# A change to a kernel

A Trainium2 kernel in raw Bass. Each change is traced through the code before it is run; then its result is given, and at the end why.

## The inputs

From the reference program:

~~~python
D_MODEL = 2048
BATCH = 1
SEQ = 256
DEPTH = 1
GDN_HEADS = 8
GDN_HEAD_DIM = 128
GDN_WIDTH = GDN_HEADS * GDN_HEAD_DIM
GDN_CONV = 4
GDN_CHUNK = 64
MOBA_HEADS = 8
MOBA_HEAD_DIM = 128
MOBA_WIDTH = MOBA_HEADS * MOBA_HEAD_DIM
MOBA_BLOCK = 256
MOBA_TOPK = 3
MOBA_QBLOCK = 64
ROPE_THETA = 500000.0
ROPE_DIM = MOBA_HEAD_DIM // 4
D_FF = 5632
FFN_CONV = 3
NORM_EPS = 1e-6
NEG_INF = -1e30
IN_SPLITS = (3 * GDN_WIDTH, GDN_HEADS, GDN_HEADS, GDN_WIDTH, 3 * MOBA_WIDTH, D_MODEL, D_MODEL)
IN_DIM = sum(IN_SPLITS)
DEPTH_2 = 2
D_MIX = D_MODEL
HEAD_DIM = 128
N_HEADS_A = 8
N_HEADS_B = 8
D_A = N_HEADS_A * HEAD_DIM
D_B = N_HEADS_B * HEAD_DIM
IDX_HEADS = 16
IDX_DIM = 64
TOPK_MAX = 256
Q_BLOCK = 128
RET_CHUNK = 128
N_BUCKETS = 32
MAX_EXACT = 16
MAX_DISTANCE = 128
ROPE_BASE = 10000.0
EPS = 1e-6
IN_SIZES = (D_A, HEAD_DIM, HEAD_DIM, D_A, IDX_HEADS * IDX_DIM, IDX_DIM, IDX_HEADS, D_B, D_B, D_B, D_B)
_drawn_inputs = setup_inputs
def setup_inputs(seed=0):
    out = dict(first_inputs(seed))
    for name, value in second_inputs(seed + 1).items():
        if name != "x":
            out[name + "_2"] = value
    return out
def setup_inputs(seed=0):
    import zlib
    import numpy as np
    out = dict(_drawn_inputs(seed))
    spreads = {}
    factors = {'ln1': 4.019,
     'gdn_norm': 7.1,
     'ln2': 3.595,
     'ffn_conv_bias': 6.709,
     'b_mod_2': 2.699,
     'q_norm_gain_2': 8.0,
     'k_norm_gain_2': 8.0,
     'ret_norm_gain_2': 5.429,
     'rel_bias_2': 4.74}
    for name, (base, spread) in spreads.items():
        noise = np.random.default_rng([zlib.crc32(name.encode()), seed]).standard_normal(out[name].shape)
        drawn = base * np.exp(spread * noise) if base else spread * noise
        out[name] = jnp.asarray(drawn.astype(out[name].dtype))
    for name, factor in factors.items():
        out[name] = (out[name] * factor).astype(out[name].dtype)
    return out
~~~

## The kernel

This version passes the check below. Parts that the changes do not touch are left out, as marked.

~~~python
import math
from contextlib import ExitStack
import concourse.bass as bass
from concourse import mybir
import numpy as np
F32 = mybir.dt.float32
BF16 = mybir.dt.bfloat16
F32R = mybir.dt.float32r
I32 = mybir.dt.int32
ALU = mybir.AluOpType
ACT = mybir.ActivationFunctionType
AX = mybir.AxisListType.X
ADD, SUB, MUL, MAX, MIN = ALU.add, ALU.subtract, ALU.mult, ALU.max, ALU.min
D = 2048
S = 256
KT = D // 128
# ... lines 17 to 26 left out
SPL = 128.0
# ... lines 28 to 33 left out
C_INV1, C_INV2, C_SG1, C_SG2, C_THR, NCONST = 928, 929, 930, 931, 932, 936
# ... lines 35 to 72 left out
    for hh in range(8):
# ... lines 74 to 83 left out
        self.sem, self.by, self.n, self.at, self.rehearsal = sem, by, 0, {}, True
    def begin(self):
        self.n, self.rehearsal = 0, False
    def step(self, *event):
        self.n += self.by
        self.at[event] = self.n
        return self.sem, self.by
    def after(self, *event):
        return self.sem, self.at.get(event, 1) if self.rehearsal else self.at[event]
class Slot:
    def __init__(self, at, landed=None, last=10 ** 6):
        self.at, self.landed, self.last, self.users = at, landed, last, []
# ... lines 96 to 98 left out
class Job:
    def __init__(self, kind, *at):
        self.kind, self.at, self.buf, self.hold = kind, at, {}, {}
        self.ps = self.block = self.half = None
    def now(self):
        j = Job(self.kind, *self.at)
        j.buf, j.hold, j.ps, j.block, j.half = dict(self.buf), dict(self.hold), self.ps, self.block, self.half
        return j
def mid(a, n):
    return a.unsqueeze(1).to_broadcast([a.shape[0], n, a.shape[1]])
def rep(a, n):
    return a.unsqueeze(2).to_broadcast([a.shape[0], a.shape[1], n])
# ... lines 111 to 115 left out
        program(nc, t, out, ctx)
PAUSES = {
    "xpose": (2, 1, 1), "setup": (2, 1, 1, 1, 1), "rope": (0, 2, 1), "moba": (1, 1, 1, 4, 2, 1, 1),
    "bd": (0, 3, 1), "convq": (0, 1, 1, 3, 2, 1), "convk": (0, 1, 1, 3, 2, 1), "convv": (0, 1, 1),
    "z": (0, 1), "gdn": (2, 1, 1, 1, 2) + 14 * (1,) + (1, 1, 1, 1, 1, 4, 1, 1), "merge": (0, 0, 1, 1),
# ... lines 121 to 134 stand in the diff
    "bd": ["", "", "+b -b@bd_dve.gcn"],
    "convq": ["", "", "+z", "", "+b", "-b@conv_act.root", "-z@conv_dve.inv"],
    "convv": ["", "", "+z", "-z@conv_dve.silu"],
    "z": ["+s", "-s@z_dve.silu"],
    "gdn": ["", "+a +b -a@gdn_dve.gl -b@gdn_act.br", "", "+a +b -a@gdn_dve.at3 -b@gdn_dve.qk3",
# ... lines 140 to 164 left out
def program(nc, t, out, ctx):
# ... lines 166 to 168 left out
    def signal(name, by=1):
        SG_[name] = Signal(ctx.enter_context(nc.semaphore(name)), by)
        return SG_[name]
# ... lines 172 to 176 left out
    bank = [ctx.enter_context(nc.psum_tensor(f"ps{i}", [128, 512], F32)) for i in range(8)]
    ring, ringr = twice("ring", [128, R1, CH])
    w1 = sb("w1", [128, R2, CH], F32R)
    X, XR = twice("X", [128, 2, D])
    hh, hhi = twice("hh", [128, KT, S])
    hlo = sb("hlo", [128, KT, S], F32R)
    cst = sb("cst", [128, NCONST])
# ... lines 184 to 202 left out
    ident = cst[:, C_ID:C_ID + 128]
# ... lines 204 to 210 left out
    flat2 = lambda v: v.rearrange("p a s -> p (a s)")
    pair = lambda v: v.rearrange("p (h s) -> p h s", h=2)
    ssq, ssf = sm[:, 0:8], sm[:, 352:360]
    rst, rs2 = sm[:, 8:12], sm[:, 360:364]
    eps_c, eps4_c, eps512_c, eps128_c = (sm[:, i:i + 1] for i in (12, 13, 14, 15))
    bd, gd, bet, gcn = two(sm[:, 16:48]), two(sm[:, 48:64]), two(sm[:, 64:80]), two(sm[:, 80:96])
# ... lines 217 to 224 left out
    gsp, shp = sm[:, 464:480], sm[:, 480:496]
    GQ, GK, GV = carve(0, 8, S), carve(2048, 8, S), carve(4096, 8, S)
    MQ, MK, MV = carve(6144, 8, S), carve(8192, 8, S), carve(10240, 2, GW)
# ... lines 228 to 276 left out
    def col(name, i):
        return VT[:, vec[name] + i:vec[name] + i + 1]
    def cols(name, i, n):
        return VT[:, vec[name] + i:vec[name] + i + n]
    in_x = [signal(f"in_x{i}", 16) for i in range(2)]
    in_const, in_vec0, in_vec, in_rows = (signal(f"in_{n}", 16) for n in ("const", "vec0", "vec", "rows"))
    own = [Slot((ring[:, i, :], ringr[:, i, :]), signal(f"in_ring{i}", 16)) for i in range(R1)]
    own_w1 = [Slot(w1[:, i, :]) for i in range(R2)]
    in_gate = [signal(f"in_gate{i}", 16) for i in range(2)]
    in_x2 = [signal(f"in_again{i}", 16) for i in range(2)]
    in_final, in_bias, in_decay, stored = (signal(n, 16) for n in ("in_final_norm", "in_bias", "in_decay", "stored"))
    in_lent = [signal(f"in_lent{i}", 16) for i in range(NLENT)]
    w1_done, w2_done, gemm = signal("w1_done"), signal("w2_done"), signal("gemm_done")
    mod_dve, modend_pe, modend_dve = signal("mod_dve"), signal("modend_pe"), signal("modend_dve")
# ... lines 291 to 297 stand in the diff
    moba_pe, moba_act, moba_dve = (signal(f"moba_{n}") for n in ("pe", "act", "dve"))
    bd_pe, bd_act, bd_dve = (signal(f"bd_{n}") for n in ("pe", "act", "dve"))
    conv_pe, conv_act, conv_dve = (signal(f"conv_{n}") for n in ("pe", "act", "dve"))
    z_act, z_dve = signal("z_act"), signal("z_dve")
    gdn_pe, gdn_act, gdn_dve, gdn_pool = (signal(f"gdn_{n}") for n in ("pe", "act", "dve", "pool"))
    gb_act, yb_dve = signal("gb_act"), signal("yb_dve")
    merge_act, merge_dve, merge_pool = (signal(f"merge_{n}") for n in ("act", "dve", "pool"))
    resid_dve, half_dve, down_dve = signal("resid_dve"), signal("half_dve"), signal("down_dve")
    up_act, up_dve, up_pool = (signal(f"up_{n}") for n in ("act", "dve", "pool"))
# ... lines 307 to 318 left out
    chunks, blocks, steps = [], [], []
    def add(w, c0, n, kt, orient, x, kind, at, need=None, dup=False, fresh=False, k0=0):
# ... lines 321 to 329 left out
    short, queue = [], []
# ... lines 331 to 335 left out
    norm_now, mod_uses, modends = [0], [], []
    def event(text, job):
        s, ev = text.split(".")
        return SG_[s], (ev, *job.at)
# ... lines 340 to 345 stand in the diff
            if seg == 0:
                return [("+", "s"), ("+", "b"), ("-", "s", [(norm_pe, ("bc", n))])]
            u = [("+", f"s{2 * seg - 2}")] if seg <= 8 else [("-", "b", [(norm_dve, ("s", n, 14))])]
            return u + ([("-", f"s{2 * seg - 4}", [(lo, ("lo", n, 2 * seg - 4))])] if seg > 1 else [])
        kinds = USES.get(job.kind, ())
        u = []
        for part in (kinds[seg] if seg < len(kinds) else "").split():
            name, _, given = part[1:].partition("@")
            u.append((part[0], name, [event(g, job) for g in given.split("&")] if given else None))
        return u
    def phase(job, seg):
        for sign, name, *given in uses_of(job, seg):
            pool = free_stages if name[0] in "sz" else free_banks
            if sign == "+":
                take(job, name, pool)
            else:
                pool.append((job.buf[name], given[0]))
        steps.append(("phase", job.now(), seg))
    def inline(kind, *at):
        job = Job(kind, *at)
        for seg in range(len(PAUSES.get(kind, ())) + 1):
            phase(job, seg)
    def enqueue(q, jobs, seg=0):
        q.append([[(j, s, (PAUSES[j.kind] + (0,))[s]) for j in jobs
                   for s in range(seg, len(PAUSES[j.kind]) + (j is jobs[-1]))], 0])
    def step_jobs():
        for q, n in ((short, len(short)), (queue, 2)):
            for line in q[:n]:
# ... lines 374 to 376 left out
                if line[0]:
                    job, seg, pause = line[0].pop(0)
# ... lines 379 to 386 left out
        kind, b, k, m = chunks[j]
# ... lines 388 to 401 left out
    def next_split():
        j = at_split[0]
        while j < len(chunks) and chunks[j][0] == "mod":
            j += 1
        while w1_free and w1_free[0][0].last < j:
            w1_free.pop(0)
        return j if w1_free and j < at_send[0] else None
    def ensure(j):
        while at_split[0] <= min(j, len(chunks) - 1):
# ... lines 411 to 418 stand in the diff
            s, after = raw_free.pop(0)
            j = at_send[0]
            if s.last < j:
                continue
# ... lines 423 to 427 left out
        kind, b, k, m = chunks[j]
# ... lines 429 to 449 left out
    def norm(meanwhile=()):
        for line in xlines:
            while line[0]:
                phase(*line[0].pop(0)[:2])
        xlines.clear()
        job = Job("norm", norm_now[0])
        for seg in range(10):
            phase(job, seg)
            if 2 * seg - 2 in meanwhile:
                ensure(meanwhile[2 * seg - 2])
        norm_now[0] += 1
    def evacuate(b):
        kind, at = b["kind"], b["at"]
# ... lines 463 to 477 left out
        for hf, job in enumerate(jobs):
# ... lines 479 to 493 left out
        if kind in ("resid", "down") or (kind == "oevac" and at[0] == 0):
# ... lines 495 to 506 left out
    def run_block(n, b, j):
# ... lines 508 to 510 left out
        b["clear"] = emptied[n % 2]
        while True:
            kind, cb, k0, m = chunks[j]
            if kind == "mod":
                ring_free(j)
# ... lines 516 to 522 stand in the diff
            ring_free(j)
            j += 1
            if k0 + m == b["kt"]:
                break
            step_jobs()
        emptied[n % 2] = evacuate(b)
        step_jobs()
# ... lines 530 to 551 stand in the diff
        add(W1, 4112 + 512 * blk, 512, KT, "CM", "h0", "rope", ("mq", blk), None if blk else [first_norm], fresh=not blk)
        add(W1, 5136 + 512 * blk, 512, KT, "CM", "h0", "rope", ("mk", blk))
        add(W1, 6160 + 512 * blk, 512, KT, "TM", "h0", "mv", (blk,))
    add(W1, 3072, 16, KT, "TM", "h0", "bd", (), [launch(*[Job("moba", hp) for hp in range(4)])])
    def qkv(blk):
        for kind, c0 in (("q", 0), ("k", 1024), ("v", 2048)):
            add(W1, c0 + 512 * blk, 512, KT, "CM", "h0", "conv", (kind, blk))
# ... lines 559 to 673 left out
    for at, c in puts:
        by.setdefault(at, []).append(c)
    chunks[:] = [x for i, c in enumerate(chunks) for x in (*by.get(i, ()), c)]
    for kind, b, k, m in chunks:
# ... lines 678 to 680 left out
    at = 0
    for n, b in enumerate(blocks):
        at = run_block(n, b, at)
    finish_jobs()
    def hold(e, J, *names):
        for name in names:
            for s, ev in J.hold[name]:
                e.wait_ge(*s.after(*ev))
    def st(J, name):
        return stg_buf[J.buf[name]]
    def pb(J, name):
        return bank[J.buf[name]]
    def normed(n):
        return norm_dve.after("lo", n, KT - 2)
    def x_ready(n, i, j):
        if n == 0:
            return in_x[i].after("x")
        return (resid_dve.after("x", i, j), down_dve.after("g", i, j), o_dve.after("x", 0, i, j))[n - 1]
# ... lines 699 to 719 left out
        kind, b, k, m = chunks[j]
# ... lines 721 to 754 left out
    def sync_program(e):
# ... lines 756 to 762 left out
        def loads(J, seg):
            e.dma_start(alog, t["gdn_a_log"].rearrange("a h -> (a h)").partition_broadcast(128)).then_inc(*in_rows.step("alog"))
            e.dma_start(dtb, t["gdn_dt_bias"].rearrange("a h -> (a h)").partition_broadcast(128)).then_inc(*in_rows.step("dtb"))
            e.dma_start(levf, t["cst"][:, C_LEV:NLOAD].rearrange("p (l n) -> p l n", l=7)).then_inc(*in_rows.step("lev"))
            e.dma_start(pos_i, t["positions"].rearrange("a s -> (a s)").partition_broadcast(128)).then_inc(*in_rows.step("all"))
# ... lines 768 to 770 left out
        def send(j):
# ... lines 772 to 776 left out
            c0 = b["c0"]
            for s, ev in held[j]:
                e.wait_ge(*s.after(*ev))
            if b["dup"]:
                h = n // 2
                e.dma_start(dst[:, :, 0:h], src[:, :, c0:c0 + h]).then_inc(*landed.step("half", j))
                e.dma_start(dst[:, :, h:n], src[:, :, c0:c0 + h]).then_inc(*landed.step("w", j))
            else:
                e.dma_start(dst, src[:, :, c0:c0 + n]).then_inc(*landed.step("w", j))
# ... lines 786 to 802 left out
        def bias(J, seg):
            if seg == 0:
# ... lines 805 to 815 left out
                in_bias.at[("all",)] = in_bias.n
        def oevac(J, seg):
            L, i, blk = J.at
            if L == 1:
                e.wait_ge(*o_dve.after("x", 1, i, blk))
# ... lines 821 to 831 stand in the diff
                send(*a)
            elif what == "phase" and a[0].kind in parts:
                parts[a[0].kind](*a)
        e.wait_ge(*stored.after(1, 3))
    def tensor_program(e):
        def fp(o, l, x, start=True, stop=True):
            return mm(e, o, l, x, start, stop)
# ... lines 839 to 865 left out
        def vt_block(J, name, k):
            n = min(128, VROWS - 128 * k)
            hold(e, J, name)
            e.transpose(pb(J, name)[:, 0:n], vst[0:n, k, :], ident[0:n, 0:n]).then_inc(*vt_pe.step(k))
        def vt(J, seg):
            e.wait_ge(*in_const.after("cst"))
            e.wait_ge(*in_vec0.after("all"))
            vt_block(J, "b", 0)
        def setup(J, seg):
            if seg == 1:
                e.wait_ge(*in_vec.after("all"))
# ... lines 877 to 883 left out
        def x_transposed(J, seg):
            n, j = J.at
            if seg in (1, 2):
                name, k = "ab"[seg - 1], 4 * j + 2 * (seg - 1)
                b = pb(J, name)
                hold(e, J, name)
                for i in range(2):
                    if seg == 1:
                        e.wait_ge(*x_ready(n, i, j))
                    for kk in range(2):
                        q = e.transpose(b[:, 256 * kk + 128 * i:256 * kk + 128 * i + 128],
                                        X[:, i, 128 * (k + kk):128 * (k + kk) + 128], ident)
                q.then_inc(*xpose_pe.step(f"t{seg - 1}", n, j))
        def norm(J, seg):
            n, = J.at
            if seg == 0:
                hold(e, J, "b")
                e.wait_ge(*norm_dve.after("dg", n, 1))
# ... lines 902 to 907 stand in the diff
                hold(e, J, "b")
                e.wait_ge(*rope_act.after("copy", name, hp))
                fp(pb(J, "b")[0:32, :], cst[0:32, C_PERM:C_PERM + 32], st(J, "s")[0:32, :]).then_inc(*rope_pe.step("swap", name, hp))
        def attend(J, L0, L1, sig, need):
# ... lines 912 to 920 left out
        def moba(J, seg):
# ... lines 922 to 946 left out
        def bd_job(J, seg):
# ... lines 948 to 951 left out
        def conv(J, seg):
            if seg == 4 and J.at[0] != "v":
                hold(e, J, "b")
                e.wait_ge(*conv_act.after("sq", *J.at))
# ... lines 956 to 1142 left out
        def modend(J, seg):
            if seg == 1:
# ... lines 1145 to 1147 left out
                if blk < 4:
                    for j in range(8):
                        q = fp(pb(J, "b")[:, j:j + 1], macc[:, 128 * j:128 * j + 128], ones[:, 0:1])
                else:
                    fp(pb(J, "b")[:, :], ones, macc[:, 0:512])
# ... lines 1153 to 1160 stand in the diff
            if what == "gemm":
                gemm_part(*a)
            elif what == "phase" and a[0].kind in parts:
                parts[a[0].kind](*a)
    def scalar_program(e):
        def copy(o, i, scale=1.0):
            return e.activation(o, i, ACT.Copy, scale=scale)
        def fn(o, i, f, bias=None, scale=1.0, acc=None):
# ... lines 1169 to 1172 left out
        def split(j):
# ... lines 1174 to 1178 left out
            copy(wslot[j].at[:, 0:n], slot[j].at[0][:, 0:n], scale=SPL).then_inc(*w1_done.step(j))
        def first(o, x):
            return copy(o, x, scale=1.0 / (SPL + 1.0))
        def block_over(J):
            e.wait_ge(*gemm.after(*J.block["end"]))
        def squares(J, seg):
            n, i, j = J.at
            dst = ssf if n == 4 else ssq
            hold(e, J, "s")
            e.wait_ge(*(down_dve.after("x", i, j) if n == 2 else down_dve.after("g", i, j) if n == 4 else x_ready(n, i, j)))
            fn(st(J, "s"), X[:, i, 512 * j:512 * j + 512], ACT.Square,
               acc=dst[:, 4 * i + j:4 * i + j + 1]).then_inc(*sumsq.step("sq", n, i, j))
        def ahead(J, seg):
            e.wait_ge(*eps_set.after("all"))
# ... lines 1193 to 1197 left out
        def vt(J, seg):
            vt_block(J, "b", 0).then_inc(*vt_act.step("copy", 0))
        def rope_table(dve, mine):
            return
        def setup(J, seg):
# ... lines 1203 to 1210 left out
            if seg == 4:
                e.wait_ge(*in_rows.after("all"))
                copy(lev[:, :, :], levf).then_inc(*setup_act.step("lev"))
                e.wait_ge(*setup_act.after("vt5"))
                fn(gsc, cols("c", 0, 16), ACT.Tanh, scale=0.5).then_inc(*setup_act.step("tanh"))
# ... lines 1216 to 1220 left out
        def rope2(J, seg):
            if seg == 1:
                e.wait_ge(*rope2_dve.after("r"))
                fn(cs[:, 1, :], ROPE2W[3], ACT.Sin).then_inc(*rope2_act.step("sin"))
                e.wait_ge(*rope2_dve.after("a"))
                fn(cs[:, 0, :], ROPE2W[1], ACT.Sin).then_inc(*rope2_act.step("cos"))
# ... lines 1227 to 1234 stand in the diff
                fn(rs2[:, 0:2], rs2[:, 0:2], ACT.Sqrt, bias=eps_c, scale=1.0 / D).then_inc(*rstd_act.step("rootf", n))
        def x_transposed(J, seg):
            n, j = J.at
            if seg in (1, 2):
                k = 4 * j + 2 * (seg - 1)
                e.wait_ge(*xpose_pe.after(f"t{seg - 1}", n, j))
                copy(flat2(hh[:, k:k + 2, :]), pb(J, "ab"[seg - 1])[:, :]).then_inc(*xpose_act.step(f"c{seg - 1}", n, j))
        def norm(J, seg):
            n, = J.at
            if 1 <= seg <= 8:
                k = 2 * seg - 2
                s_ = st(J, f"s{k}")
                e.wait_ge(*norm_dve.after("s", n, k))
                if n < 2:
                    first(flat2(hhi[:, k:k + 2, :]), s_).then_inc(*norm_act.step("hi", n, k))
                else:
                    for kk in range(2):
                        c = k + kk
                        fn(hhi[:, c, :], s_[:, 256 * kk:256 * kk + 256], ACT.Identity, bias=shp[:, c:c + 1], scale=gsp[:, c:c + 1])
# ... lines 1254 to 1259 stand in the diff
                block_over(J)
                copy(st(J, "s"), J.ps[J.half][:, :]).then_inc(*rope_act.step("copy", *J.at))
        def mv(J, seg):
            blk, = J.at
# ... lines 1264 to 1279 left out
        def moba(J, seg):
# ... lines 1281 to 1287 left out
            if seg == 4:
                e.wait_ge(*moba_pe.after("pt", hp))
                copy(PT0, pair(pb(J, "c")[:, :])).then_inc(*moba_act.step("pt0", hp))
                copy(PT1, pair(pb(J, "d")[:, 0:256])).then_inc(*moba_act.step("pt1", hp))
            if seg == 5:
# ... lines 1293 to 1296 left out
                first(YBw[0][hp], st(J, "s")).then_inc(*moba_act.step("hi", hp))
        def bd_evac(J, seg):
            if seg == 0:
                block_over(J)
                copy(bd[:, 0, :], J.ps[0][:, 0:16])
                copy(bd[:, 1, :], J.ps[1][:, 0:16]).then_inc(*bd_act.step("copy1"))
            if seg == 1:
                e.wait_ge(*bd_act.after("copy1"))
                fn(bet, bd[:, :, 0:8], ACT.Tanh, scale=0.5).then_inc(*bd_act.step("tanh"))
                e.wait_ge(*bd_dve.after("abs"))
                fn(tB, tB, ACT.Exp, scale=-1.0).then_inc(*bd_act.step("exp"))
# ... lines 1308 to 1310 left out
            if seg == 2:
                e.wait_ge(*bd_dve.after("gcn"))
                fn(eg, gcn, ACT.Exp, scale=-1.0).then_inc(*bd_act.step("eg"))
        def conv(J, seg):
# ... lines 1315 to 1323 left out
            if seg == 2:
                d = {"q": GQ, "k": GK, "v": GV}[kind][:, 2 * hp:2 * hp + 2, :]
                hold(e, J, "z")
                e.wait_ge(*conv_dve.after("conv", *J.at))
                fn(st(J, "z"), flat2(d), ACT.Tanh, scale=0.5).then_inc(*conv_act.step("tanh", *J.at))
# ... lines 1329 to 1332 left out
            if seg == 5 and kind != "v":
                e.wait_ge(*conv_pe.after("sum", *J.at))
                fn(st(J, "z")[:, 0:4], pb(J, "b")[:, 0:4], ACT.Sqrt, bias=eps512_c if kind == "q" else eps4_c,
                   scale=128.0 if kind == "q" else 1.0).then_inc(*conv_act.step("root", *J.at))
# ... lines 1337 to 1450 left out
        def bias(J, seg):
            if seg > 0 and seg % 3 == 0:
                i = seg // 3 - 1
                qt, kb = ((0, 0), (1, 0), (1, 1))[i // 4]
                dst, c0 = B0 if qt == 0 else B1, 128 * kb + 8 * (i % 4)
# ... lines 1456 to 1491 left out
        def qn(J, seg):
            L, hp = J.at
            if seg == 0:
# ... lines 1495 to 1497 left out
                copy(flat2(QA[:, 2 * hp:2 * hp + 2, :]), J.ps[J.half][:, :], scale=col("qn", L)).then_inc(*qn_act.step("copy", L, hp))
            if seg == 3:
                e.wait_ge(*qn_pe.after("sum", L, hp))
                fn(st(J, "s")[:, 0:4], pb(J, "b")[:, 0:4], ACT.Sqrt, bias=eps128_c, scale=128.0).then_inc(*qn_act.step("root", L, hp))
        def sparse(J, seg):
# ... lines 1503 to 1508 left out
            if seg == 4:
                e.wait_ge(*sp_pe.after("pt", L, hp))
                copy(PT0, pair(pb(J, "c")[:, :])).then_inc(*sp_act.step("pt0", L, hp))
                copy(PT1, pair(pb(J, "d")[:, 0:256])).then_inc(*sp_act.step("pt1", L, hp))
            if seg == 5:
                e.wait_ge(*sp_pe.after("pv", L, hp))
                copy(flat2(YAF[:, 2 * hp:2 * hp + 2, :]), pb(J, "f")[:, :]).then_inc(*sp_act.step("out", L, hp))
# ... lines 1516 to 1521 left out
        def retain(J, seg):
# ... lines 1523 to 1533 left out
            if seg == 3:
                mean, var, rs = (ret_sm[hp][:, 4 * i:4 * i + 4] for i in range(3))
                e.wait_ge(*ret_act.after("var", L, hp))
                fn(rs, var, ACT.Sqrt, bias=eps_c, scale=1.0 / 128).then_inc(*ret_act.step("root", L, hp))
# ... lines 1538 to 1542 left out
        def glu(J, seg):
            L, ab, hp = J.at
            if seg == 0:
                hold(e, J, "z")
                block_over(J)
                fn(st(J, "z"), J.ps[J.half][:, :], ACT.Tanh, scale=0.5).then_inc(*glu_act.step("tanh", *J.at))
            if seg == 2:
                e.wait_ge(*glu_pool.after("y", *J.at))
# ... lines 1551 to 1558 stand in the diff
        for what, *a in steps:
            if what == "split":
                split(*a)
            elif what == "phase" and a[0].kind in parts:
                parts[a[0].kind](*a)
    def vector_program(e):
        def tt(o, a, b, op):
            return e.tensor_tensor(o, a, b, op)
        def ts(o, a, s1, op0, s2=None, op1=None):
            if op1 is None:
                return e.tensor_scalar(o, a, s1, None, op0)
            return e.tensor_scalar(o, a, s1, s2, op0, op1)
        def stt(o, a, s, b, op0, op1):
            return e.scalar_tensor_tensor(o, a, s, b, op0, op1)
        def red(o, a, op):
            return e.tensor_reduce(o, a, AX, op)
        def split(j):
# ... lines 1576 to 1578 left out
            stt(rounded[:, 0:n], raw[:, 0:n], SPL + 1.0, wslot[j].at[:, 0:n], MUL, SUB).then_inc(*w2_done.step(j))
        def second(o, x, x1):
            return stt(o, x1, -SPL, x, MUL, ADD)
        def mod_part(j):
# ... lines 1583 to 1587 left out
            for kk in range(m):
                k = k0 + kk
                if k == 0:
# ... lines 1591 to 1593 left out
                    ts(a, w[:, 0, :], c2[:, 0:1], MUL).then_inc(*mod_dve.step("k", L, blk, k))
                else:
                    e.wait_ge(*mod_dve.after("k", L, blk, k - 1))
                    stt(a, w[:, kk, :], c2[:, k:k + 1], a, MUL, ADD).then_inc(*mod_dve.step("k", L, blk, k))
        def modend(J, seg):
# ... lines 1599 to 1610 left out
        def rope_table(sig, act_sig, posint, inv, sgn, work):
# ... lines 1612 to 1614 left out
            ts(a, posf, inv, MUL).then_inc(*sig.step("a0"))
            e.wait_ge(*sig.after("a0"))
            ts(n_, a, 1.0 / (2 * math.pi), MUL, 12582912.0, ADD).then_inc(*sig.step("n0"))
            e.wait_ge(*sig.after("n0"))
            ts(n_, n_, 12582912.0, SUB).then_inc(*sig.step("t0"))
            for i, c in enumerate(TWO_PI):
                e.wait_ge(*sig.after(f"t{i}"))
                stt(r_, n_, -c, r_ if i else a, MUL, ADD).then_inc(*sig.step(f"t{i + 1}"))
            e.wait_ge(*sig.after("t4"))
            ts(r_, r_, math.pi, MIN, -math.pi, MAX).then_inc(*sig.step("r"))
            e.wait_ge(*sig.after("r"))
            ts(a, r_, math.pi / 2, ADD).then_inc(*sig.step("a1"))
            e.wait_ge(*sig.after("a1"))
            ts(n_, a, math.pi, ALU.is_gt, -2 * math.pi, MUL).then_inc(*sig.step("n1"))
# ... lines 1629 to 1631 left out
            ts(a, a, math.pi, MIN, -math.pi, MAX).then_inc(*sig.step("a"))
            e.wait_ge(*act_sig.after("sin"))
            ts(cs[:, 1, :], cs[:, 1, :], sgn, MUL).then_inc(*sig.step("sin"))
        def setup(J, seg):
            if seg == 4:
                e.wait_ge(*setup_act.after("tanh"))
                stt(c2, gsc, 1.0, cols("c", 0, 16), ADD, MUL).then_inc(*setup_dve.step("c2a"))
                e.wait_ge(*setup_dve.after("c2a"))
                ts(c2, c2, 0.5, MUL).then_inc(*setup_dve.step("c2"))
            if seg == 5:
                e.wait_ge(*in_rows.after("all"))
                rope_table(setup_dve, setup_act, pos_i, cst[:, C_INV1:C_INV1 + 1], cst[:, C_SG1:C_SG1 + 1], ROPE1W)
        def rope2(J, seg):
            if seg == 1:
# ... lines 1646 to 1654 stand in the diff
            if n == 2:
                red(rs2[:, 0:2], two(ssf), ADD).then_inc(*rstd_dve.step("f0", n))
                e.wait_ge(*rstd_dve.after("f0", n))
                tt(rs2[:, 0:2], rs2[:, 0:2], rst[:, 2:4], MUL).then_inc(*rstd_dve.step("f1", n))
                e.wait_ge(*rstd_dve.after("f1", n))
                tt(rs2[:, 0:2], rs2[:, 0:2], rst[:, 2:4], MUL).then_inc(*rstd_dve.step("f2", n))
                e.wait_ge(*rstd_act.after("rootf", n))
                e.reciprocal(rs2[:, 2:4], rs2[:, 0:2]).then_inc(*rstd_dve.step("finv", n))
                e.wait_ge(*rstd_dve.after("finv", n))
                e.tensor_copy(rs2[:, 0:2], rst[:, 2:4]).then_inc(*rstd_dve.step("old", n))
                e.wait_ge(*rstd_dve.after("old", n))
                tt(rst[:, 2:4], rst[:, 2:4], rs2[:, 2:4], MUL).then_inc(*rstd_dve.step("both", n))
            if n >= 2:
                L = n - 2
                e.wait_ge(*modend_dve.after("out", L, 3))
                stt(gsc, modcm[:, L, 16:32], 1.0, cols("ng", 16 * L, 16), ADD, MUL).then_inc(*rstd_dve.step("gain0", n))
                e.wait_ge(*rstd_dve.after("gain0", n))
# ... lines 1672 to 1689 stand in the diff
                k = 2 * seg - 2
                s_ = st(J, f"s{k}")
# ... lines 1692 to 1704 stand in the diff
            if seg > 1:
                k = 2 * seg - 4
                e.wait_ge(*norm_act.after("hi", n, k))
                second(flat2(hlo[:, k:k + 2, :]), st(J, f"s{k}"), flat2(hhi[:, k:k + 2, :])).then_inc(*norm_dve.step("lo", n, k))
        def rope(J, seg):
# ... lines 1710 to 1712 left out
            d, s_ = (MQ if name == "mq" else MK)[:, 2 * hp:2 * hp + 2, :], st(J, "s")
            if seg == 1:
# ... lines 1715 to 1717 left out
                tt(d, pair(s_), mid(cs[:, 0, :], 2), MUL).then_inc(*rope_dve.step("cos", name, hp))
            if seg == 2:
# ... lines 1720 to 1722 left out
                tt(z, pair(pb(J, "b")[0:32, :]), mid(cs[0:32, 1, :], 2), MUL).then_inc(*rope_dve.step("sin", name, hp))
                e.wait_ge(*rope_dve.after("sin", name, hp))
                tt(d[0:32, :, :], d[0:32, :, :], z, ADD).then_inc(*rope_dve.step("sum", name, hp))
        def softmax(seg, L0, L1, mcol, rcol, sig, exp_done, scale, at, bias):
            if seg == 0:
                red(mcol[:, 0:2], L0, MAX).then_inc(*sig.step("max0", *at))
                red(mcol[:, 2:4], L1, MAX).then_inc(*sig.step("max1", *at))
                e.wait_ge(*sig.after("max1", *at))
                ts(mcol, mcol, -scale, MUL).then_inc(*sig.step("neg", *at))
# ... lines 1732 to 1734 left out
        def moba(J, seg):
# ... lines 1736 to 1738 left out
            if seg == 0:
# ... lines 1740 to 1742 left out
                tt(L0, pair(pb(J, "a")[:, 0:256]), mid(causal0, 2), ADD).then_inc(*moba_dve.step("m0", hp))
                tt(L1, pair(pb(J, "b")[:, :]), mid(causal, 2), ADD).then_inc(*moba_dve.step("m1", hp))
# ... lines 1745 to 1749 left out
            if seg == 6:
                e.wait_ge(*moba_act.after("hi", hp))
                second(YBw[1][hp], st(J, "s"), YBw[0][hp]).then_inc(*moba_dve.step("lo", hp))
        def bd_job(J, seg):
            if seg == 1:
                e.wait_ge(*bd_act.after("tanh"))
                ts(bet, bet, 1.0, ADD, 0.5, MUL).then_inc(*bd_dve.step("bet"))
                e.wait_ge(*in_rows.after("all"))
                tt(tA, bd[:, :, 8:16], mid(dtb, 2), ADD).then_inc(*bd_dve.step("z"))
                e.wait_ge(*bd_dve.after("z"))
                ts(tB, tA, -1.0, MUL).then_inc(*bd_dve.step("neg"))
# ... lines 1761 to 1763 left out
                ts(tA, tA, 0.0, MAX).then_inc(*bd_dve.step("pos"))
# ... lines 1765 to 1768 left out
                stt(gd, tA, -1.0, mid(alog, 2), MUL, MUL).then_inc(*bd_dve.step("g"))
            if seg == 2:
                e.wait_ge(*bd_pe.after("sum"))
                ts(gcn, two(pb(J, "b")[:, 0:16]), -1.0, MUL).then_inc(*bd_dve.step("gcn"))
                e.wait_ge(*bd_act.after("eg"))
                tt(beg, bet[:, 1, :], eg[:, 1, :], MUL).then_inc(*bd_dve.step("beg"))
        def conv(J, seg):
# ... lines 1776 to 1890 left out
        def merge(J, seg):
            blk, hf = J.at
            if seg == 1:
                s_ = st(J, "s")
# ... lines 1895 to 1901 left out
        def resid(J, seg):
            i, blk = J.at
            xs = X[:, i, 512 * blk:512 * blk + 512]
# ... lines 1905 to 1907 left out
        def half(J, seg):
            i, blk, part = J.at
            xs = X[:, i, 512 * blk:512 * blk + 512]
# ... lines 1911 to 1914 left out
        def down(J, seg):
            i, blk = J.at
            xs = X[:, i, 512 * blk:512 * blk + 512]
# ... lines 1918 to 1966 left out
        def scalex(J, seg):
            if seg < 8:
                i, j = seg // 4, seg % 4
                xs = X[:, i, 512 * j:512 * j + 512]
# ... lines 1971 to 2048 left out
        def rot(J, seg):
            L, name, hp = J.at
            if seg == 1:
# ... lines 2052 to 2060 left out
                tt(d, pair(J.ps[J.half][:, :]), mid(cs[:, 0, :], 2), MUL).then_inc(*rot_dve.step("m", *J.at))
        def retain(J, seg):
# ... lines 2063 to 2066 left out
            s_, t_ = st(J, "s"), st(J, "z")
            mean, var, rs = (ret_sm[hp][:, 4 * i:4 * i + 4] for i in range(3))
            sv = s_.rearrange("p (u d) -> p u d", u=4)
            if seg == 0:
# ... lines 2071 to 2073 left out
                tt(pair(s_), pair(pb(J, "a")[:, :]), DM[:, h0:h0 + 2, 0:256], MUL).then_inc(*ret_dve.step("s0", L, hp))
                tt(pair(t_[:, 0:256]), pair(pb(J, "b")[:, 0:256]), DM[:, h0:h0 + 2, 0:128], MUL).then_inc(*ret_dve.step("s1", L, hp))
            if seg == 2:
                e.wait_ge(*ret_act.after("out", L, hp))
                ts(mean, mean, -1.0 / 128, MUL).then_inc(*ret_dve.step("mean", L, hp))
                e.wait_ge(*ret_dve.after("mean", L, hp))
                tt(sv, sv, rep(mean, 128), ADD).then_inc(*ret_dve.step("x", L, hp))
            if seg == 4:
# ... lines 2082 to 2084 left out
                tt(sv, sv, rep(var, 128), MUL).then_inc(*ret_dve.step("y", L, hp))
        def glu(J, seg):
            L, ab, hp = J.at
            if seg == 0:
                z = st(J, "z")
                e.wait_ge(*glu_act.after("tanh", *J.at))
                stt(z, z, 1.0, J.ps[J.half][:, :], ADD, MUL).then_inc(*glu_dve.step("silu", *J.at))
            if seg == 3:
                e.wait_ge(*glu_act.after("hi", *J.at))
                second(Y2w[ab][1][hp], st(J, "z"), Y2w[ab][0][hp]).then_inc(*glu_dve.step("lo", *J.at))
        def oevac(J, seg):
            L, i, blk = J.at
            xs, s_ = X[:, i, 512 * blk:512 * blk + 512], st(J, "s")
            hold(e, J, "s")
            e.wait_ge(*gemm.after(*J.block["end"]))
            e.wait_ge(*modend_dve.after("out", L, 4 + blk // 2))
            stt(s_, J.ps[i][:, :], 0.5, GB[:, 512 * blk:512 * blk + 512], MUL, MUL).then_inc(*o_dve.step("e", L, i, blk))
            e.wait_ge(*o_dve.after("e", L, i, blk))
            tt(xs, xs, s_, ADD).then_inc(*o_dve.step("x", L, i, blk))
# ... lines 2104 to 2110 stand in the diff
                 "retain": retain, "glu": glu, "oevac": oevac}
        for what, *a in steps:
            if what == "split":
                split(*a)
            elif what == "mod":
                mod_part(*a)
            elif what == "phase" and a[0].kind in parts:
                parts[a[0].kind](*a)
    def pool_program(e):
        def tt(o, a, b, op):
            return e.tensor_tensor(o, a, b, op)
        def gdn(J, seg):
            bt, = J.at
            G = Gdn(bt)
            if seg == 3:
                e.wait_ge(*gdn_dve.after("at3", bt))
                e.wait_ge(*gdn_act.after("br", bt))
                tt(flat2(G.AT), flat2(G.AT), flat2(G.PP), MUL).then_inc(*gdn_pool.step("at", bt))
# ... lines 2129 to 2133 left out
            if seg == 5 or (seg % 2 == 1 and 7 <= seg <= 15):
# ... lines 2135 to 2137 left out
                e.memset(flat2(G.PP), 0.0).then_inc(*gdn_pool.step(f"zero{l}", bt))
# ... lines 2139 to 2142 left out
        def merge(J, seg):
            blk, hf = J.at
            if seg == 1:
                s_, k = st(J, "s"), 4 * blk + 2 * hf
                e.wait_ge(*merge_dve.after("gate", blk, hf))
                e.wait_ge(*yb_dve.after(f"y{hf}", blk))
                tt(s_, s_, flat2(GBT[:, k:k + 2, :]), ADD).then_inc(*merge_pool.step("sum", blk, hf))
        def up(J, seg):
            val, j, hf = J.at
            if seg == 1 and val:
                z = st(J, "z")
                e.wait_ge(*up_dve.after("conv", *J.at))
                e.wait_ge(*up_dve.after("silu", 0, j, hf))
                tt(z, z, flat2(SG[:, 2 * hf:2 * hf + 2, :]), MUL).then_inc(*up_pool.step("mul", *J.at))
        def bias(J, seg):
# ... lines 2158 to 2161 left out
            if seg % 3 == 1 and seg < 37:
# ... lines 2163 to 2166 left out
                tt(REL, mid(PQR[:, 128 * qt:128 * qt + 128], 8),
                   rep(PKC[:, 32 * kb + 8 * jh:32 * kb + 8 * jh + 8], 128), ADD).then_inc(*bias_pool.step(f"rel{i}"))
        def indexer(J, seg):
            L, = J.at
            if 1 <= seg <= 7:
# ... lines 2172 to 2175 left out
                tt(a0, a0, pair(st(J, "s")[:, 0:256]), ADD).then_inc(*idx_pool.step(f"g0{seg}", L))
                tt(a1, a1, pair(st(J, "z")), ADD).then_inc(*idx_pool.step(f"g1{seg}", L))
        def kn(J, seg):
            if seg == 1:
                s_, z = st(J, "s")[:, 0:256], st(J, "z")[:, 0:256]
# ... lines 2181 to 2200 left out
        def glu(J, seg):
            L, ab, hp = J.at
# ... lines 2203 to 2207 left out
        parts = {"gdn": gdn, "merge": merge, "upv": up,
# ... lines 2209 to 2212 left out
    for engine in (sync_program, tensor_program, scalar_program, vector_program, pool_program):
# ... lines 2214 to 2254 left out
~~~

## The check

Each version is built for the chip and then run in the instruction-level simulator with its race detector on. The run must end, and the outputs must be finite and agree with the reference within bounds. A version can fail by a data race, a semaphore race, a deadlock, NaN or inf, wrong values, a read of memory that it has not written, or a refusal by the build. The simulator fills memory that was never written with NaN and refuses most reads of bytes that still belong to an earlier tile.

## Change 1, to the kernel above

~~~diff
--- before.py
+++ after.py
@@ -121,14 +121,15 @@
     "upg": (0, 1, 1), "upv": (0, 1, 1), "bias": (6,) + 12 * (2, 3, 1), "rope2": (12, 1), "modend": (3,),
     "scalex": 8 * (1,), "indexer": 13 * (1,), "kn": (0, 3, 2, 1), "qn": (0, 1, 2, 1),
     "sparse": (1, 1, 1, 4, 2, 1), "rot": (0, 1), "retain": (2, 2, 2, 1, 3, 1, 1), "glu": (0, 1, 1),
+    "first": 9 * (1,),
 }
 USES = {
     "sumsq": ["+s -s@sumsq.sq"],
+    "sumsqd": ["+s -s@rstd_dve.q"],
     "vt": ["+b -b@vt_act.copy"],
     "setup": ["", "+a -a@setup_act.vt1 +b -b@setup_act.vt2", "+a -a@setup_act.vt3 +b -b@setup_act.vt4",
               "+a -a@setup_act.vt5"],
     "xpose": ["", "+a -a@xpose_act.c0", "+b -b@xpose_act.c1"],
-    "xpose0": ["", "+a -a@xpose_dve.c0", "+b -b@xpose_dve.c1"],
     "rope": ["+s", "", "+b +z -b@rope_dve.sin -s@rope_dve.cos&rope_pe.swap -z@rope_dve.sum"],
     "moba": ["+a +b -a@moba_dve.m0 -b@moba_dve.m1", "", "", "+s", "-s@moba_pe.pt +c +d -c@moba_act.pt0 -d@moba_act.pt1",
              "+f -f@moba_act.out +s", "-s@moba_dve.lo"],
@@ -291,7 +292,7 @@
     eps_set, sumsq, vt_pe, vt_act = signal("eps_set"), signal("sumsq"), signal("vt_pe"), signal("vt_act")
     rstd_dve, rstd_act = signal("rstd_dve"), signal("rstd_act")
     norm_pe, norm_dve, norm_act = (signal(f"norm_{n}") for n in ("pe", "dve", "act"))
-    xpose_pe, xpose_act, xpose_dve = (signal(f"xpose_{n}") for n in ("pe", "act", "dve"))
+    xpose_pe, xpose_act = (signal(f"xpose_{n}") for n in ("pe", "act"))
     setup_pe, setup_act, setup_dve = (signal(f"setup_{n}") for n in ("pe", "act", "dve"))
     rope_pe, rope_act, rope_dve = (signal(f"rope_{n}") for n in ("pe", "act", "dve"))
     mv_act = signal("mv_act")
@@ -340,6 +341,14 @@
     def take(job, name, pool):
         job.buf[name], job.hold[name] = pool.pop(0)
     def uses_of(job, seg):
+        if job.kind == "first":
+            if seg == 0:
+                return [("+", "s")]
+            k, u = 2 * seg - 2, []
+            if seg <= 8:
+                u = [("+", f"b{k}"), ("+", f"s{k}"), ("-", f"b{k}", [(norm_dve, ("s", 0, k)), (norm_act, ("hi", 0, k))])]
+            return u + ([("-", f"s{k - 2}", [(norm_dve, ("lo", 0, k - 2))])] if seg > 1 else
+                        []) + ([("-", "s", [(norm_pe, ("x", 0, 14))])] if seg == 9 else [])
         if job.kind == "norm":
             n, = job.at
             lo = norm_dve
@@ -411,8 +420,8 @@
             assert next_split() is not None
             split_chunk(at_split[0])
             at_split[0] += 1
-    def look_ahead():
-        while next_split() is not None:
+    def look_ahead(most):
+        while next_split() is not None and next_split() <= most:
             ensure(next_split())
     def send_all():
         while at_send[0] < len(chunks) and raw_free:
@@ -516,7 +525,7 @@
                 j += 1
                 continue
             assert cb is b
-            look_ahead()
+            look_ahead(j + 2 if b is blocks[0] else len(chunks))
             assert at_split[0] > j
             steps.append(("gemm", j))
             b["end"] = (j,)
@@ -530,22 +539,26 @@
         return j
     W1 = t["w_in"][0]
     def first_norm():
+        inline("ahead")
         for i in range(2):
-            for j in range(4):
+            for j in range(4 - 2 * i):
                 inline("sumsq", 0, i, j)
+        for j in (2, 3):
+            inline("sumsqd", 0, 1, j)
         inline("vt", 0)
-        for j in range(4):
-            job = Job("xpose0", 0, j)
-            phase(job, 1)
-            phase(job, 2)
-            if j == 1:
-                inline("rstd", 0)
+        inline("rstd", 0)
         inline("loads")
-        norm({0: 0, 2: 1, 6: 2, 8: 3, 12: 4})
+        job = Job("first", 0)
+        for seg in range(4):
+            phase(job, seg)
+            if seg in (1, 2):
+                ensure(seg - 1)
+        norm_now[0] += 1
+        enqueue(short, [job], 4)
         enqueue(short, [Job("setup")])
         for i in range(4):
             lend(f"X{i}", (flat2(X), flat2(XR)), CH * i, "raw" if i else "w1", b_gb[i],
-                 [(xpose_pe, ("t1", 0, 3)), (sumsq, ("sq", 0, 1, 3))])
+                 [(norm_pe, ("x", 0, 14)), (sumsq, ("sq", 0, 1, 1)), (rstd_dve, ("q", 0, 1, 3))])
     def launch(*jobs):
         return lambda: [enqueue(queue, [j]) for j in jobs]
     for blk in range(2):
@@ -821,11 +834,10 @@
                 e.dma_start(out[0, 128 * i:128 * i + 128, 512 * blk:512 * blk + 512],
                             X[:, i, 512 * blk:512 * blk + 512]).then_inc(*stored.step(i, blk))
         e.dma_start(X[:, 0, :], t["x"][0, 0:128, :]).then_inc(*in_x[0].step("x"))
-        e.dma_start(cst[:, :], t["cst"][:, 0:NCONST]).then_inc(*in_const.step("cst"))
         for name, src in list(zip(vec, vecs))[:3]:
             load_vec(vec[name], src, in_vec0, name)
         in_vec0.at[("all",)] = in_vec0.n
-        e.dma_start(X[:, 1, :], t["x"][0, 128:256, :]).then_inc(*in_x[1].step("x"))
+        e.dma_start(cst[:, :], t["cst"][:, 0:NCONST]).then_inc(*in_const.step("cst"))
         parts = {"loads": loads, "final": final, "decay": decay_mask, "gate": gate, "bias": bias, "oevac": oevac}
         for what, *a in steps:
             if what == "send":
@@ -902,6 +914,17 @@
                 for i in range(2):
                     q = fp(pb(J, "b")[:, 128 * i:128 * i + 128], ones, st(J, "s")[:, 128 * i:128 * i + 128])
                 q.then_inc(*norm_pe.step("bc", n))
+        def first_norm(J, seg):
+            if 1 <= seg <= 8:
+                k = 2 * seg - 2
+                b = pb(J, f"b{k}")
+                hold(e, J, f"b{k}")
+                e.wait_ge(*norm_dve.after("dg", 0, 1))
+                for kk in range(2):
+                    for i in range(2):
+                        q = fp(b[:, 256 * kk + 128 * i:256 * kk + 128 * i + 128],
+                               X[:, i, 128 * (k + kk):128 * (k + kk) + 128], st(J, "s")[:, 128 * i:128 * i + 128])
+                q.then_inc(*norm_pe.step("x", 0, k))
         def rope(J, seg):
             name, hp = J.at
             if seg == 2:
@@ -1153,8 +1176,8 @@
                     hold(e, J, "c")
                     q = fp(pb(J, "c")[:, :], ones, macc[:, 512:1024])
                 q.then_inc(*modend_pe.step("sum", L, blk))
-        parts = {"vt": vt, "setup": setup, "xpose": x_transposed, "xpose0": x_transposed, "norm": norm, "rope": rope,
-                 "moba": moba, "bd": bd_job,
+        parts = {"vt": vt, "setup": setup, "xpose": x_transposed, "first": first_norm, "norm": norm,
+                 "rope": rope, "moba": moba, "bd": bd_job,
                  "convq": conv, "convk": conv, "gdn": gdn, "bias": bias, "indexer": indexer, "kn": kn, "qn": qn,
                  "sparse": sparse, "retain": retain, "modend": modend}
         for what, *a in steps:
@@ -1227,8 +1250,6 @@
         def rstd(J, seg):
             n, = J.at
             e.wait_ge(*rstd_dve.after("sum", n))
-            if n == 0:
-                e.wait_ge(*eps_set.after("all"))
             fn(rst[:, 0:2], rst[:, 0:2], ACT.Sqrt, bias=eps_c, scale=1.0 / D).then_inc(*rstd_act.step("root", n))
             if n == 2:
                 e.wait_ge(*rstd_dve.after("f2", n))
@@ -1254,6 +1275,15 @@
                         q = fn(s_[:, 256 * kk:256 * kk + 256], s_[:, 256 * kk:256 * kk + 256], ACT.Identity,
                                bias=modcm[:, n - 2, c:c + 1], scale=gsc[:, c:c + 1])
                     q.then_inc(*norm_act.step("hi", n, k))
+        def first_norm(J, seg):
+            if 1 <= seg <= 8:
+                k = 2 * seg - 2
+                e.wait_ge(*norm_pe.after("x", 0, k))
+                if k == 0:
+                    e.wait_ge(*norm_dve.after("gain", 0))
+                for kk in range(2):
+                    q = copy(hhi[:, k + kk, :], pb(J, f"b{k}")[:, 256 * kk:256 * kk + 256], scale=gsp[:, k + kk:k + kk + 1])
+                q.then_inc(*norm_act.step("hi", 0, k))
         def rope(J, seg):
             if seg == 0:
                 hold(e, J, "s")
@@ -1551,8 +1581,9 @@
                 if ab == "a":
                     e.wait_ge(*ret_pe.after("sv", L, 1))
                 first(Y2w[ab][0][hp], st(J, "z")).then_inc(*glu_act.step("hi", *J.at))
+        e.dma_start(X[:, 1, :], t["x"][0, 128:256, :]).then_inc(*in_x[1].step("x"))
         parts = {"sumsq": squares, "ahead": ahead, "vt": vt, "setup": setup, "rope2": rope2, "rstd": rstd,
-                 "xpose": x_transposed, "norm": norm, "rope": rope, "mv": mv, "moba": moba, "bd": bd_evac, "convq": conv,
+                 "xpose": x_transposed, "first": first_norm, "norm": norm, "rope": rope, "mv": mv, "moba": moba, "bd": bd_evac, "convq": conv,
                  "convk": conv, "convv": conv, "z": z_evac, "gdn": gdn, "gb": gb, "merge": merge, "upg": up, "upv": up,
                  "bias": bias, "ki": ki, "wi": wi_evac, "qi": qi, "va": va, "vb": vb, "kn": kn, "qn": qn,
                  "sparse": sparse, "rot": rot, "retain": retain, "glu": glu}
@@ -1646,9 +1677,19 @@
                 e.wait_ge(*in_bias.after("all"))
                 e.wait_ge(*normed(1))
                 rope_table(rope2_dve, rope2_act, PQR, cst[:, C_INV2:C_INV2 + 1], cst[:, C_SG2:C_SG2 + 1], ROPE2W)
+        def squares(J, seg):
+            n, i, j = J.at
+            s_, xs = st(J, "s"), X[:, i, 512 * j:512 * j + 512]
+            hold(e, J, "s")
+            e.wait_ge(*x_ready(n, i, j))
+            tt(s_, xs, xs, MUL).then_inc(*rstd_dve.step("x", *J.at))
+            e.wait_ge(*rstd_dve.after("x", *J.at))
+            red(ssq[:, 4 * i + j:4 * i + j + 1], s_, ADD).then_inc(*rstd_dve.step("q", *J.at))
         def rstd(J, seg):
             n, = J.at
-            e.wait_ge(*sumsq.after("sq", 4 if n == 2 else n, 1, 3))
+            if n == 0:
+                e.wait_ge(*rstd_dve.after("q", 0, 1, 3))
+            e.wait_ge(*sumsq.after("sq", 4 if n == 2 else n, 1, 3 if n else 1))
             red(rst[:, 0:2], two(ssq), ADD).then_inc(*rstd_dve.step("sum", n))
             e.wait_ge(*rstd_act.after("root", n))
             e.reciprocal(rst[:, 2:4], rst[:, 0:2]).then_inc(*rstd_dve.step("inv", n))
@@ -1672,18 +1713,27 @@
                 ts(gsp, gsc, 1.0 / (SPL + 1.0), MUL)
                 ts(shp, modcm[:, L, 0:16], 1.0 / (SPL + 1.0), MUL).then_inc(*rstd_dve.step("gain", n))
             e.wait_ge(*rstd_dve.after("gain" if n >= 2 else "inv", n))
-        def x_transposed(J, seg):
-            n, j = J.at
-            if seg in (1, 2):
-                k = 4 * j + 2 * (seg - 1)
-                e.wait_ge(*xpose_pe.after(f"t{seg - 1}", n, j))
-                e.tensor_copy(flat2(hh[:, k:k + 2, :]), pb(J, "ab"[seg - 1])[:, :]).then_inc(*xpose_dve.step(f"c{seg - 1}", n, j))
+        def first_norm(J, seg):
+            if seg == 0:
+                hold(e, J, "s")
+                e.wait_ge(*in_const.after("cst"))
+                for i in range(2):
+                    ts(st(J, "s")[:, 128 * i:128 * i + 128], ident, rst[:, 2 + i:3 + i], MUL).then_inc(*norm_dve.step("dg", 0, i))
+                e.wait_ge(*vt_act.after("copy", 0))
+                ts(gsp, cols("ln1", 0, 16), 1.0 / (SPL + 1.0), MUL).then_inc(*norm_dve.step("gain", 0))
+            if 1 <= seg <= 8:
+                k = 2 * seg - 2
+                hold(e, J, f"s{k}")
+                e.wait_ge(*norm_pe.after("x", 0, k))
+                tt(pair(st(J, f"s{k}")), pair(pb(J, f"b{k}")[:, :]), rep(cols("ln1", k, 2), 256), MUL).then_inc(*norm_dve.step("s", 0, k))
+            if seg > 1:
+                k = 2 * seg - 4
+                e.wait_ge(*norm_act.after("hi", 0, k))
+                second(flat2(hlo[:, k:k + 2, :]), st(J, f"s{k}"), flat2(hhi[:, k:k + 2, :])).then_inc(*norm_dve.step("lo", 0, k))
         def norm(J, seg):
             n, = J.at
             if seg == 0:
                 hold(e, J, "s")
-                if n == 0:
-                    e.wait_ge(*in_const.after("cst"))
                 for i in range(2):
                     ts(st(J, "s")[:, 128 * i:128 * i + 128], ident, rst[:, 2 + i:3 + i], MUL).then_inc(*norm_dve.step("dg", n, i))
             if 1 <= seg <= 8:
@@ -1692,13 +1742,11 @@
                 hold(e, J, f"s{k}")
                 if k == 0:
                     e.wait_ge(*norm_pe.after("bc", n))
-                    if n == 0:
-                        e.wait_ge(*vt_act.after("copy", 0))
-                e.wait_ge(*(xpose_act if n else xpose_dve).after(f"c{k % 4 // 2}", n, k // 4))
+                e.wait_ge(*xpose_act.after(f"c{k % 4 // 2}", n, k // 4))
                 bc = pb(J, "b")[:, 0:256]
                 if n < 2:
                     for kk in range(2):
-                        q = stt(s_[:, 256 * kk:256 * kk + 256], hh[:, k + kk, :], col(("ln1", "ln2")[n], k + kk), bc, MUL, MUL)
+                        q = stt(s_[:, 256 * kk:256 * kk + 256], hh[:, k + kk, :], col("ln2", k + kk), bc, MUL, MUL)
                 else:
                     q = tt(pair(s_), hh[:, k:k + 2, :], mid(bc, 2), MUL)
                 q.then_inc(*norm_dve.step("s", n, k))
@@ -2104,7 +2152,8 @@
         for i, v in enumerate((EPS, 4 * EPS, 512 * EPS, 128 * EPS)):
             q = e.memset(sm[:, 12 + i:13 + i], v)
         q.then_inc(*eps_set.step("all"))
-        parts = {"modend": modend, "setup": setup, "rope2": rope2, "rstd": rstd, "xpose0": x_transposed, "norm": norm,
+        parts = {"modend": modend, "setup": setup, "rope2": rope2, "rstd": rstd, "sumsqd": squares, "first": first_norm,
+                 "norm": norm,
                  "rope": rope, "moba": moba, "bd": bd_job, "convq": conv, "convk": conv, "convv": conv, "z": z_silu,
                  "gdn": gdn, "yb": yb, "merge": merge, "resid": resid, "half": half, "down": down, "upg": up, "upv": up, "bias": bias,
                  "scalex": scalex, "indexer": indexer, "kn": kn, "qn": qn, "sparse": sparse, "rot": rot,
~~~

### Trace

1. Hunks in order.
- PAUSES gains `"first": 9 * (1,)`. USES gains `sumsqd` and loses `xpose0`.
- The signal `xpose_dve` goes.
- `uses_of` gains a "first" branch: stage `s`, and per k a bank `b{k}` and a stage `s{k}`.
- `look_ahead` takes a bound, `j + 2` in block 0.
- `first_norm` in the schedule: `ahead`, six ACT square jobs, two DVE square jobs, `vt`, `rstd`, `loads`, segments 0-3 of "first", the rest queued. The lent X slots get new hold events.
- Sync: the X half 1 load goes, `cst` moves later. ACT issues the load of X half 1.
- PE: new `first_norm` writes banks from X and the diagonal.
- ACT: the eps wait goes from `rstd`; new `first_norm` writes `hhi` from the bank.
- DVE: new `squares`, a changed wait in `rstd`, new `first_norm` writing `gsp`, `s{k}`, `hlo`. `norm` loses its n == 0 cases.

2. Squares. ACT runs (0,0..3) and (1,0..1), filling `ssq` columns 0-5. DVE runs (1,2) and (1,3): column `4*1+2` = 6 and 7. All eight are written. DVE `tt` into `s_` is followed by `rstd_dve.after("x", ...)` before `red`, so that same-engine read has its wait. `rstd` waits for `q(0,1,3)` and `sq(0,1,1)`, the last increments of each kind. Both [128,512] inputs are the same bytes of X, so start quadrants agree.

3. Eps. Is `eps_c` still ordered before the Sqrt? `inline("ahead")` places an ACT wait `eps_set.after("all")` earlier in the same ACT stream, and the sequencer cannot pass it. The removed wait is covered.

4. X loads. `in_x[1]` is now raised by an ACT DMA, a legal HWDGE queue, once, by 16. ACT (1,0) and DVE (1,2) wait through `x_ready`. PE reads X only after `norm_dve.after("dg", 0, 1)`; that follows DVE's waits on `q` and on `sq`, and ACT waited for `in_x[0]` before `sq`. Closed transitively.

5. PE arithmetic, k = 0. Four matmuls: columns 0:128 and 128:256 for tile 0, 256:512 for tile 1. The operands are X `[128 tokens, 128 d]` and diag(rstd) `[128,128]`; the result is `[d, tokens]` scaled by rstd. The output is 512 fp32, one bank. Each has start set, which clears bits over the bank but no data, and nothing accumulates, so the four coexist. For k = 14 the tiles are 14 and 15, X columns up to 2048: in range.

6. Scale values. `gsp = ln1/129`, written on DVE after `vt_act` copy 0. ACT waits for `gain` at k = 0, and the later trips follow. `hhi = bank * gsp[c]`, a pointer scale with Copy, the form `qn` uses too. DVE computes `s = bank * ln1` via `rep(cols, 256)`, shape [128,2,256], one PSUM input. `lo = s - 128*hi`. The split stays consistent to rounding.

7. Interleaving. Segments 0-3 give lo for k = 0 and k = 2. X is lent as four pieces of `CH` over 4096 columns, so CH = 1024 and a 512-column chunk holds two k tiles. Chunk j then needs segment j+2. If a pause of 1 means the next `step_jobs`, segment 4+j comes after gemm j: gemm 2 has segments 4 and 5, gemm 7 has segment 9 (after gemm 5). The pause counting is left out. With that reading no PE wait is for a later PE instruction.

8. Lent slots. The X0 slot waits for `norm_pe x 14`, in segment 8, after gemm 4. Could a split take it too early and stall ACT ahead of its own `hi`? Before gemm 4 splits reach at most 4+2 = 6, so seven own w1 slots suffice even without any being freed. `R2` is left out, so this stays open but is plainly what the `look_ahead` bound serves. Raw slots only stall the sync queue, and x 14 does not need those later sends.

9. Bank release. `b{k}` is released on both `norm_dve s` and `norm_act hi`, so PE's next write waits for both readers. Stage `s{k}` is released on `lo`, and `s` on `x 14`. Write-after-read is covered.

10. Who orders the two readers of `b{k}`? ACT: `e.wait_ge(*norm_pe.after("x", 0, k))`, then copy. DVE: the same wait, then `tt(...)`. At k = 2 neither waits for the other, and both read all 128 partitions of one bank. The Trainium skill's PSUM page says that a ScalarE read beside a VectorE read in one bank and quadrant raises `PSUM_COLLISION`, at disjoint columns too. At k = 0 ACT waits for `gain`, which DVE finishes before its own `tt`, so the two still start together. In the printed old norm ACT never read DVE's bank. Nothing closes this.

11. Is `s{k}` complete when `second` reads it? Old path: ACT waited for `norm_dve.after("s", n, k)` before `hi`, so the wait for `hi` before `second` covered the stage write. New path: ACT waits for `norm_pe x k`, and at k = 0 for `gain`, but not for `norm_dve s`. Trace DVE for k = 0:
- segment 1: `tt` writes s0, increments `s(0,0)`;
- perhaps split 0, whose instruction is on ring and w slots;
- segment 2: hold `s2`, wait `x 2`, `tt` writes s2; wait `hi(0,0)`, `second` reads s0.
`x 2` on PE waits for `hold b2` and `dg`. The bank b2 is another bank unless only one were free, so `s(0,0)` is not behind it. `hi(0,0)` follows `x 0` and `gain`, both before `tt` s0 in the chain. So no wait follows the write of s0.

12. Step 11 needs weighing. The Vector engine page says the DRAIN does not make a same-engine read-after-write safe, and that a semaphore or one intervening DVE op removed the stale read in measurement. One op (`tt` s2) does intervene; at k = 14 the intervening op is `second` for 12. On the chip the bytes are then probably right. As a matter of semaphore ordering the pair is unordered, while the printed DVE code puts waits between such pairs: `c2a` before `c2`, `e` before `x`, and the new `x` before `q`.

13. Remaining: `norm` for n = 1 uses `col("ln2", ...)` and `xpose_act`, and `norm_now[0] += 1` keeps numbering right. `in_const` is waited by DVE before `ident`. `gsp` is rewritten only for n >= 2.

14. Weighing. Arithmetic and shapes hold. Two orders went missing when ACT stopped waiting for `norm_dve s`: the stage write against `second` on DVE, and ACT's read against DVE's read of `b{k}`. The first is unordered on every schedule and met at k = 0, the second is a same-bank access started by one increment. Both are data races rather than wrong arithmetic. A detector that trusts in-order completion on one engine and ignores read against read would let it pass; a deadlock would need a small `R2` or slower pauses. The forecast is a data race in the new first norm.

Verdict before the run: it fails with a data race (chance of passing: 36 in 100).

### Result

The version failed with a data race.

~~~text
PsumBankConflict: PSUM bank conflict (core 0): Activation READ(ps5) and the earlier DVE READ(ps5) both use PSUM bank 5, partitions 0-31, and nothing orders them: the earlier instruction is DVE instruction #14 and engine Activation is only synchronized with DVE instructions through #13.
Prior Instruction I-20391 : DVE TensorTensor wait:S[norm_pe]>=1 out=[dt.float32@stg_set+1024:[[3584, 128], [1, 512]]] in=[dt.float32@ps5_set:[[512, 128], [1, 512]], dt.float32@VT_set:[[648, 128], [1, 2], [0, 256]]] op=AluOpType.mult  update:S[norm_dve]++1
Current Instruction I-16238 : ACT Activation wait:S[norm_dve]>=3 out=[dt.float32r@hh_r_set:[[4096, 128], [1, 256]]] in=[dt.float32@ps5_set:[[512, 128], [1, 256]], 0, dt.float32@sm_set+464:[[512, 128], [1, 1]], 0] func=ActivationFunctionType.Copy 
~~~

## Trying a fix

Step 10 found it: on ps5, ACT's `hi` copy waits only for `norm_dve` >= 3, `gain`, while DVE's `tt`, instruction #14, goes on `norm_pe` >= 1. ACT must wait for `s` at every k, which also closes step 11.

~~~diff
--- before.py
+++ after.py
@@ -1280,6 +1280,5 @@
                 k = 2 * seg - 2
                 e.wait_ge(*norm_pe.after("x", 0, k))
-                if k == 0:
-                    e.wait_ge(*norm_dve.after("gain", 0))
+                e.wait_ge(*norm_dve.after("s", 0, k))
                 for kk in range(2):
                     q = copy(hhi[:, k + kk, :], pb(J, f"b{k}")[:, 256 * kk:256 * kk + 256], scale=gsp[:, k + kk:k + kk + 1])
~~~

ACT's copy now follows DVE's read of the same bank, and `second`, waiting for `hi`, follows the stage write. The `s` count for k = 0 is 4, past `gain`, so `gsp` stays covered. DVE's `tt` for k needs no `hi` of that k, so the wait closes no cycle by itself. Left: a slot deadlock through left-out pool sizes or pauses, or a race that the first message hid. Chance of passing: 85 in 100.

The patched version passed the check.

The pass confirms that the added wait closes the fault; the patched version was not run on a chip. It cures it: it gives up the overlap of the two readers, which the bank forbids, and fixes that DVE reads first. "Waits only for `norm_dve` >= 3" is false: `e.wait_ge(*norm_pe.after("x", 0, k))` stands before it. "Must" is too strong: DVE could wait for `hi` before its `tt`, with a separate wait for step 11. That alternative was not run.

## Why change 1 failed

The rule is on the Trainium skill's PSUM page: two engines may not use one bank and quadrant at once, reads against reads included. Before the change DVE copied the bank to `hh` and ACT read only a stage, after `norm_dve.after("s", n, k)`. The release of `b{k}` on both events orders PE's next write, not the two readers.

The fault could show on a chip: by that page, overlapping reads raise `PSUM_COLLISION` and mostly return wrong data. Whether these two overlap in a given execution was not tried.

The trace in hindsight. The forecast was right, and step 10 decided it: it named the two readers, their shared start, and that `gain` comes before DVE's read. Step 14 listed the stage write against `second` first, but the message reports the bank reads.

Steps 11 and 12, on `s{k}` read by `second`, are not settled by either run. The patched version orders that pair as well: ACT waits for `s`, and `second` waits for `hi`. Step 7 rested on left-out lines for the pauses and inferred `CH = 1024` without its definition; step 8 left `R2` open. The patched version keeps the same schedule of jobs and passed, so neither doubt brings a deadlock in the simulator.

To carry over. When a change makes a second engine read a PSUM bank directly instead of a copied stage, look for an order between the two readers where they share a quadrant of the bank, by a wait of one on the other or by a chain of waits; a shared wait on the producer, or a release that lists both, does not order them. Check also which same-engine pairs the dropped wait had covered.
